# A change to a kernel

A Trainium2 kernel in raw Bass. Each change is traced through the code before it is run; then its result is given, and at the end why.

## The inputs

From the reference program:

~~~python
D_MODEL = 1024
BATCH = 1
SEQ = 512
DEPTH = 1
DEC_BATCH = 8
DEC_SEQ = 8
PAST_LEN = 1024
PAGE_SIZE = 128
GLA_HEADS = 4
GLA_DK = 64
GLA_DV = 128
GLA_GATE_RANK = 16
GLA_TAU = 16.0
GLA_CHUNK = 64
NSA_HEADS = 8
NSA_KV_HEADS = 2
NSA_GROUP = NSA_HEADS // NSA_KV_HEADS
NSA_HD = 64
CMP_LEN = 32
CMP_STRIDE = 16
SEL_BLOCK = 64
N_SEL = 8
WINDOW = 512
NSA_QBLOCK = 128
N_EXPERTS = 32
TOP_K = 4
D_EXPERT = 1024
SWIGLU_LIMIT = 7.0
SWIGLU_ALPHA = 1.702
MOE_BLOCK = 128
RMS_EPS = 1e-6
NEG_INF = -1e30
FORCE_SCORE = 1e4
GLA_QK_WIDTH = GLA_HEADS * GLA_DK
GLA_WIDTH = GLA_HEADS * GLA_DV
NSA_WIDTH = NSA_HEADS * NSA_HD
NSA_KV_WIDTH = 2 * NSA_KV_HEADS * NSA_HD
IN_SPLITS = (GLA_QK_WIDTH, GLA_QK_WIDTH, GLA_WIDTH, GLA_WIDTH, GLA_GATE_RANK,
             NSA_WIDTH, NSA_KV_WIDTH, NSA_KV_WIDTH, NSA_KV_WIDTH, 3 * NSA_HEADS)
D_IN = sum(IN_SPLITS)
MIX_WIDTH = GLA_WIDTH + NSA_WIDTH
kernel_name = "hymba_gla_nsa_moe_adaln_step"
~~~

The reference program's inputs, by name, type and shape:

~~~text
x_prompt: float32 [1, 512, 1024]
x_sample: float32 [8, 8, 1024]
c_prompt: float32 [1, 1024]
c_sample: float32 [8, 1024]
cache_cmp: float32 [1, 80, 128, 2, 2, 64]
cache_sel: float32 [1, 80, 128, 2, 2, 64]
state_win: float32 [1, 8, 512, 2, 2, 64]
state_gla: float32 [1, 8, 4, 64, 128]
page_table: int32 [8, 8]
w_ada: float32 [1, 1024, 6144]
b_ada: float32 [1, 6144]
g_mix: float32 [1, 1024]
g_ffn: float32 [1, 1024]
w_in: float32 [1, 1024, 2856]
w_a2: float32 [1, 16, 256]
b_a: float32 [1, 256]
g_gla: float32 [1, 128]
phi_pe: float32 [1, 2, 32, 64]
phi_w: float32 [1, 2, 2048, 64]
w_out: float32 [1, 1024, 1024]
w_router: float32 [1, 1024, 32]
b_router: float32 [1, 32]
w_gate: float32 [1, 32, 1024, 1024]
b_gate: float32 [1, 32, 1024]
w_up: float32 [1, 32, 1024, 1024]
b_up: float32 [1, 32, 1024]
w_down: float32 [1, 32, 1024, 1024]
b_down: float32 [1, 32, 1024]
g_final: float32 [1024]
~~~

## The kernel

This version passes the check below. Parts that the changes do not touch are left out, as marked.

~~~python
from contextlib import ExitStack
import numpy as np
import concourse.bass as bass
from concourse import mybir
F32 = mybir.dt.float32
F32R = mybir.dt.float32r
BF16 = mybir.dt.bfloat16
I32 = mybir.dt.int32
U32 = mybir.dt.uint32
ALU = mybir.AluOpType
ACT = mybir.ActivationFunctionType
AX = mybir.AxisListType
P = 128
D = 1024
KT = D // P
SEQ = 512
NSEQ, TS = 8, 8
NTOK = SEQ + NSEQ * TS
TILES = [(t * P, P) for t in range(SEQ // P)] + [(SEQ, NSEQ * TS)]
NT = len(TILES)
ST = NT - 1
PAST, PAGE = 1024, 128
GH, DK, DV, GRANK, CHUNK = 4, 64, 128, 16, 64
KVH, GRP, HD = 2, 4, 64
# ... lines 25 to 30 left out
ARENA = 53200
NEG = -1e30
C_GQ, C_GK, C_GV, C_GR = 0, 256, 512, 1024
C_GA = 1536
C_NQ = C_GA + GRANK
C_KC, C_KS, C_KW = C_NQ + 512, C_NQ + 768, C_NQ + 1024
C_NG = C_NQ + 1280
DIN = C_NG + 3 * KVH * GRP
NCH = 6
CW = DIN // NCH
# ... lines 41 to 46 left out
    cols, parts, at = {}, [], 0
# ... lines 48 to 81 left out
CONST_COLS, CONST_ARRAY, N_CONST_A, N_CONST_B = constants()
class Core:
    def __init__(self, nc, ctx, io):
        self.nc, self.ctx, self.io = nc, ctx, io
        self.arena_at = (nc.sbuf_base + 31) // 32 * 32
        self.arena = ctx.enter_context(nc.sbuf_tensor("arena", [P, ARENA], F32))
        self.psum = ctx.enter_context(nc.psum_tensor("banks", [P, 8, 512], F32))
        self.top = 0
        self.sems, self.carried = [], []
    def sem(self, name, carry=False):
        s = self.nc.alloc_semaphore(name=name)
        (self.carried if carry else self.sems).append(s)
        return s
# ... lines 95 to 100 left out
    def take(self, words):
        at = self.top
        self.top += (words + 7) // 8 * 8
        return self.arena[:, at:at + words]
    def const(self, name):
        at, n = CONST_COLS[name]
        return self.consts[:, at:at + n]
class Stack:
    def __init__(self, core, at, end, tensor=None):
        self.tensor, self.at, self.end = core.arena if tensor is None else tensor, at, end
    def take(self, words):
        at = self.at
        self.at += (words + 7) // 8 * 8
        assert self.at <= self.end, (self.at, self.end)
        return self.tensor[:, at:at + words]
def linker(engine, sem, count=None):
    count = [0] if count is None else count
    def link(ins):
        count[0] += 1
        ins.then_inc(sem, 1)
        engine.wait_ge(sem, count[0])
    return link
# ... lines 123 to 130 stand in the diff
    CH = KT * CW
    landing, low, high = (core.named(name, own.at + at * CH, n * CH)
                          for name, at, n in (("w_in_landing", 0, 3), ("w_in_low", 0, 3), ("w_in_high", 3, 2)))
    own.take(3 * CH)
    early = [core.arena[:, own.at + i * 4 * D:own.at + (i + 1) * 4 * D].rearrange("p (k n) -> p k n", k=2) for i in range(4)]
    own.take(2 * CH)
    hTh, hTl = (core.named(name, own.at + i * KT * NTOK, KT * NTOK).rearrange("p (k n) -> p k n", k=KT)
# ... lines 138 to 155 stand in the diff
    whigh_flat = [high[:, i * CH:(i + 1) * CH] for i in range(2)]
# ... lines 157 to 159 left out
    STEPS, HC = NCH * ST, CW // 2
    ORDER = [1, 0] + list(range(2, NCH))
    LATE = 2 * KT
# ... lines 163 to 168 stand in the diff
    s_win = [core.sem(f"win_in{i}") for i in range(3)]
# ... lines 170 to 175 left out
    s_one, s_rstd, s_xn, s_xT, s_xTa, s_xTd = (core.sem(n) for n in ("sumsq_filled", "rstd_ready", "x_normed", "normedT_ps", "normedT_by_act", "normedT_by_dve"))
    s_full, s_hh, s_hl = (core.sem(n) for n in ("modulated", "modulated_rounded", "modulated_split"))
    s_pj, s_pja, s_pjd = (core.sem(n) for n in ("proj_ps", "proj_by_act", "proj_by_dve"))
# ... lines 179 to 184 stand in the diff
    core.s_modout = core.sem("mod_out", carry=True)
    def loads_of(c):
        return c // 3 + (0 if c % 3 == 0 else 1)
    with nc.Block() as block:
        @block.sync
        def _(sp):
# ... lines 191 to 213 left out
            sp.dma_start(gT, io["g_mix"].rearrange("a (p k) -> (a p) k", k=KT)).then_inc(s_g, 16)
            for i in range(4):
                sp.dma_start(early[i], w_ada[:, 2 * i:2 * i + 2, 0:2 * D]).then_inc(s_early[i], 16)
            for a in range(2):
                sp.dma_start(wchunk[0][:, a * KT // 2:(a + 1) * KT // 2, :], w_in[:, a * KT // 2:(a + 1) * KT // 2, 0:CW]
                             ).then_inc(s_first[a], 16)
            for c in range(1, 3):
                load_w_in(c)
# ... lines 222 to 227 stand in the diff
                if i in place_of and place_of[i] + 2 < LATE:
# ... lines 229 to 243 left out
        def _(act):
# ... lines 245 to 263 left out
            for kt in range(KT):
                if kt % (KT // 2) == 0:
                    act.wait_ge(s_first[kt // (KT // 2)], 16)
                act.activation(whigh[0][:, kt, :].bitcast(F32R), wchunk[0][:, kt, :], ACT.Copy).then_inc(s_wh0, 1)
            for kt in range(KT):
                act.wait_ge(s_full, kt + 1)
                act.activation(hTh[:, kt, 0:SEQ].bitcast(F32R), hT[:, kt, 0:SEQ], ACT.Copy).then_inc(s_hh, 1)
            round_weights(1)
            def lower(n):
# ... lines 273 to 281 stand in the diff
                    act.wait_ge(s_pj, i + 1)
                    act.activation(proj[0:TILES[t][1], t, c * CW:(c + 1) * CW], ps[0:TILES[t][1], 4 + i % 4, 0:CW],
                                   ACT.Copy).then_inc(s_pja, 1)
                if t == ST - 1 and c + 2 < NCH:
                    round_weights(c + 2)
        @block.vector
        def _(dve):
# ... lines 289 to 298 left out
            def columns(t):
                t0, n = TILES[t]
                dve.wait_ge(s_xT, t + 1)
                dve.tensor_copy(hT[:, 4:8, t0:t0 + n], x_banks(t)[:, 1]).then_inc(s_xTd, 1)
# ... lines 303 to 350 left out
            def upper(n):
# ... lines 352 to 361 stand in the diff
                        for j in range(4):
                            rows = slice(32 * j, 32 * j + 9)
                            dve.tensor_tensor(mod[rows, b, :], mod[rows, b, :], ps[rows, ADA + b, :], ALU.add).then_inc(s_modcp, 1)
                if i % 2 == 1:
                    dve.wait_ge(s_pj, i + 1)
                    dve.tensor_copy(proj[0:TILES[t][1], t, c * CW:(c + 1) * CW],
                                    ps[0:TILES[t][1], 4 + i % 4, 0:CW]).then_inc(s_pjd, 1)
# ... lines 369 to 373 left out
        def _(pe):
            pe.wait_ge(s_const, 16)
            pe.wait_ge(s_silu, 1)
            cv = c9.rearrange("s (p k) -> s k p", k=KT)
# ... lines 378 to 415 left out
            columns = ident.rearrange("r (a h s) -> r h a s", a=2, h=2)[:, :, :, 0:9]
# ... lines 417 to 425 left out
            def samples(n):
# ... lines 427 to 432 left out
                pe.wait_ge(s_full, KT)
# ... lines 434 to 439 stand in the diff
                                         wchunk[c % 3][:, kt, h * HC:(h + 1) * HC], start=(kt == 0), stop=(kt == KT - 1))
                last.then_inc(s_sp, 1)
            def product(c, t, kt):
                t0, n = TILES[t]
                for j, (h, w) in enumerate(terms(c, kt)):
                    last = pe.matmul(ps[0:n, 4 + t, 0:CW], h[:, kt, t0:t0 + n].bitcast(F32R),
# ... lines 446 to 451 stand in the diff
                pe.wait_ge(s_wl0, kt + 1)
                pe.wait_ge(s_hl, kt + 1)
                for t in range(ST):
                    last = product(0, t, kt)
                    if kt == KT - 1:
                        last.then_inc(s_pj, 1)
            samples(1)
            for i in range(ST, STEPS):
                c, t = divmod(i, ST)
                if t == 0:
                    pe.wait_ge(s_wl, c)
# ... lines 463 to 469 stand in the diff
                    q = place_of[i]
# ... lines 471 to 520 stand in the diff
        return ps[0:n, bank, 256 * i:256 * i + 2 * n].rearrange("p (j n) -> p j n", j=2)
    def kt_at(t):
        bank, i = (6 + t // 2, t % 2) if t < ST else (4, 0)
        return ps[0:TILES[t][1], bank, 256 * i:256 * i + 256]
    def update_at(c):
        bank = (6 if c < CH // 2 else 0) + c % 2
        i = c % (CH // 2) // 2
        return ps[:, bank, 256 * i:256 * i + 256].rearrange("p (j v) -> p j v", j=2)
    def update_b_at(b):
        bank = (6 if b < NSEQ // 2 else 0) + b % (NSEQ // 2) // 2
        return ps[:, bank, 256 * (b % 2):256 * (b % 2) + 256].rearrange("p (j v) -> p j v", j=2)
    def out_at(t, e):
        bank, i = (2 + 2 * (t // 2) + e, t % 2) if t < ST else (4 + e, 0)
        return ps[0:TILES[t][1], bank, 256 * i:256 * i + 256].rearrange("p (j v) -> p j v", j=2)
    half = [slice(0, 64), slice(64, 128)]
# ... lines 536 to 546 stand in the diff
            sp.dma_start(core.page_no[0:1, 0:2 * NTILE], io["page_table"].rearrange("b n -> (b n)").unsqueeze(0)
                         ).then_inc(core.s_pageno, 16)
            for h in range(KVH):
                rows = slice(64 * h, 64 * h + 64)
# ... lines 551 to 577 left out
        def _(pool):
            pool.memset(att, 0.0).then_inc(s_zero, 1)
            pool.memset(qdb, 0.0).then_inc(s_zero, 1)
            pool.wait_ge(s_zero, 2)
            pool.memset(proj[64:P, ST, C_GV:C_GV + 512], 0.0).then_inc(s_zero, 1)
            pool.wait_ge(core.s_pageno, 16)
            pool.wait_ge(s_zero, 3)
            pool.memset(r4, 1.0).then_inc(s_zero, 1)
            for i, page in page_numbers(core, pool, 1, range(SLOTS // 2)):
# ... lines 587 to 627 stand in the diff
                    last = pe.transpose(kt_at(t)[:, j * P:(j + 1) * P], kend[:, j, t0:t0 + n], ident)
# ... lines 629 to 646 left out
            def outputs(t):
                pe.wait_ge(s_s, 2 * t + 1)
                for j in range(2):
# ... lines 650 to 653 left out
                    for i, r in enumerate(half):
                        c = 2 * t + i
                        if c > 0:
                            for e in range(2):
                                last = pe.matmul(out_at(t, e)[r, j, :], qd[half[e], j, CHUNK * c:CHUNK * (c + 1)],
                                                 st[half[e], c - 1, j, :], start=False, stop=True)
                if t % 2 == 1:
# ... lines 661 to 668 stand in the diff
            for c in range(0, CH // 2):
# ... lines 670 to 707 left out
        def _(act):
            link = linker(act, s_act)
            def move_queries(t):
                t0, n = TILES[t]
# ... lines 712 to 737 stand in the diff
                act.wait_ge(s_ktp, p + 2)
                act.activation(kt[:, 2 * p:2 * p + 2, :].rearrange("p t n -> p (t n)"), ps[:, 6 + p, :], ACT.Copy).then_inc(s_kt, 1)
# ... lines 740 to 747 left out
            for p in range(2):
                act.wait_ge(s_o, p + 2)
                for e in range(2):
                    dst = mix[:, 2 * p:2 * p + 2, 0:512].rearrange("p t (j e v) -> p e t j v", j=2, e=2)[:, e]
                    act.activation(dst, ps[:, 2 + 2 * p + e, :].rearrange("p (t j v) -> p t j v", t=2, j=2),
                                   ACT.Copy).then_inc(s_osb, 1)
        @block.vector
        def _(dve):
            link = linker(dve, s_dve)
# ... lines 757 to 812 stand in the diff
                diag = qdb[:, j].rearrange("p b (c n) -> p (b c) n", n=TS)[:, 0::NSEQ + 1, :]
                last = dve.tensor_copy(diag, qd[:, j, SEQ:NTOK].rearrange("p (b n) -> p b n", n=TS))
            last.then_inc(s_qdb, 1)
            def masked(t, m, count):
                dve.wait_ge(s_atp, count)
                n = TILES[t][1]
                for e in range(2):
                    if t < ST:
                        dst, src = att[:, e, t:t + 2], ps[:, e + t, :].rearrange("p (t j n) -> p t j n", t=2, j=2)
                        dst, src = dst.rearrange("p t j n -> p (t j) n"), src.rearrange("p t j n -> p (t j) n")
                        rep = 4
                    else:
                        dst, src, rep = att[0:n, e, t, :, 0:n], att_at(t, e), 2
# ... lines 826 to 828 left out
            def state_step(c):
                dve.wait_ge(s_u, 3 + c % 2 + CH // 2 * (c // (CH // 2)))
                dst = st[:, c] if c < CH - 1 else end_state
                if c == 0:
                    dve.tensor_copy(dst, update_at(0)).then_inc(s_s, 1)
                    return
                dve.wait_ge(s_s, c)
                for j in range(2):
# ... lines 837 to 843 stand in the diff
            for c in range(CH // 2, CH):
                state_step(c)
            def sum_of_squares(t0, n, rows, osb, count):
                dve.wait_ge(s_osb, osb)
                if count > 1:
                    dve.wait_ge(s_ssq, count - 1)
                o = mix[0:rows, t0:t0 + n, 0:512]
                q = sq[0:rows, 0:512 * n].rearrange("p (t d) -> p t d", t=n)
                dve.tensor_tensor(q, o, o, ALU.mult).then_inc(s_sq, 1)
                dve.wait_ge(s_sq, count)
                dve.reduce_sum(r4[0:rows, 0, t0:t0 + n, :], q.rearrange("p t (h v) -> p t h v", h=GH), AX.X).then_inc(s_ssq, 1)
# ... lines 855 to 865 stand in the diff
            sum_of_squares(ST, 1, 64, 2, 1)
            dve.wait_ge(s_dec, 1)
            for i in range(2):
                bank = (6, 0)[i]
# ... lines 870 to 879 left out
    own = Stack(core, 0, core.z_consts)
    core.phi = own.take(2 * GAPS * P).rearrange("p (c l n) -> p c l n", c=2, l=GAPS)
    early = own.take(SLOTS // 2 * 512).rearrange("p (u n) -> p u n", u=SLOTS // 2)
    core.pages = [early[:, i, :] for i in range(SLOTS // 2)]
    core.pe_in = own.take(P)
    core.page_no = own.take(64).bitcast(I32)
    core.r4 = own.take(2 * GH * NT).rearrange("p (a t h) -> p a t h", a=2, t=NT)
    core.s_phi, core.s_pageno = (core.sem(n, carry=True) for n in ("phi_in", "page_numbers_in"))
    core.s_page = [[core.sem(f"page_in{i}_{u}", carry=True) for u in range(2)] for i in range(SLOTS)]
# ... lines 889 to 895 left out
def compress(core):
    nc, io, ps = core.nc, core.io, core.psum
    proj, ident = core.proj, core.const("ident")
    own = Stack(core, core.z0, core.z1)
    NB = NCMP_S
    core.kc = own.take((NSEQ + 1) * NB).rearrange("p (s n) -> p s n", n=NB)
    core.vc = own.take((NSEQ + 1) * P).rearrange("p (s n) -> p s n", n=P)
    kc, vc = core.kc, core.vc
    core.z_att = own.at
    phi, pe_in = core.phi, core.pe_in
    late = own.take(SLOTS // 2 * 512).rearrange("p (u n) -> p u n", u=SLOTS // 2)
    core.pages = pages = core.pages + [late[:, i, :] for i in range(SLOTS // 2)]
# ... lines 908 to 942 left out
    s_norm, s_sq, s_ssq, s_ln, s_rs = (core.sem(n) for n in ("gla_normed", "gla_squared", "gla_sumsq", "gla_log", "gla_rstd"))
    r4, mix = core.r4, core.mix
    sq = own.take(2 * 512).rearrange("p (t d) -> p t d", t=2)
    with nc.Block() as block:
# ... lines 947 to 1009 left out
        def _(act):
# ... lines 1011 to 1021 left out
            def finish(half):
                for c, dst in enumerate((kc, vT)):
# ... lines 1024 to 1030 left out
                    if half == 0:
                        act.activation(dst[:, NSEQ, 0:NCMP_P], whole[:, 0, c, SUB_P:SUB_P + NCMP_P], ACT.Identity,
                                       bias=pe_bias).then_inc(s_vt if c else s_kc, 1)
# ... lines 1034 to 1051 left out
        def _(dve):
# ... lines 1053 to 1060 left out
            def finish_mix(t):
                n = TILES[t][1]
                o = mix[0:n, t, 0:512]
# ... lines 1064 to 1070 stand in the diff
                    o = mix[:, ST - 2:ST, 0:512]
                    dve.tensor_tensor(sq, o, o, ALU.mult).then_inc(s_sq, 1)
                if n == 5:
                    dve.wait_ge(s_sq, 1)
                    dve.reduce_sum(r4[:, 0, ST - 2:ST, :], sq.rearrange("p t (h v) -> p t h v", h=GH), AX.X).then_inc(s_ssq, 1)
# ... lines 1076 to 1088 left out
    core.z_past = core.z1 - 4 * PAST // PAGE * 256 - 64
    top = Stack(core, core.z_past, core.z1)
    core.table = top.take(64).bitcast(I32)
    core.sel = top.take(4 * PAST // PAGE * 256).rearrange("p (u k n) -> p u k n", u=4, k=PAST // PAGE)
    core.win = core.proj[:, 0:ST, 0:SEQ // P * 256].rearrange("p u (k n) -> p u k n", k=SEQ // P)
    core.s_table = core.sem("table2_in", carry=True)
    more = core.feat.rearrange("p i n -> p (i n)")[:, GQF * NTOK:GQF * NTOK + 2 * SEQ // P * 256]
    core.more_win = more.rearrange("p (u k n) -> p u k n", u=2, k=SEQ // P)
    core.s_sel = [core.sem(f"sel_in{i}", carry=True) for i in range(HELD)]
    core.s_win = [core.sem(f"old_win_in{i}", carry=True) for i in range(HELD)]
# ... lines 1099 to 1116 left out
def prompt_attention(core):
    nc, io, ps = core.nc, core.io, core.psum
    proj, feat, mix, ident, kc, vc = core.proj, core.feat, core.mix, core.const("ident"), core.kc, core.vc
    past_buffers(core)
    own = Stack(core, core.z_att, core.z_past)
    core.gates = own.take(NT * 24).rearrange("p (t n) -> p t n", t=NT)
    core.identb = own.take(P // 2).bitcast(BF16)
    core.maskb = own.take((P + 256 + 8 + 8 * NCMP_P) // 2).bitcast(BF16)
    core.z_samp = own.at
# ... lines 1126 to 1138 left out
    SC = HD ** -0.5
    NR = 5
    BACK, TURN, OUT, CMP = 4, 5, 7, 3 * P
    s_zero, s_prep, s_ge = core.sem("prompt_kzc_zeroed"), core.sem("prompt_prep"), core.sem("gates_exp")
# ... lines 1143 to 1380 left out
    at = core.z1 - 2 * PAST // PAGE * 256
    wout1 = core.arena[:, at:core.z1].rearrange("p (k n) -> p k n", k=KT)
    return wout0, wout1, y0
def sample_attention(core):
    nc, io, ps = core.nc, core.io, core.psum
    proj, feat, mix, ident, kc, vc = core.proj, core.feat, core.mix, core.const("ident"), core.kc, core.vc
    gates, identb, maskb = core.gates, core.identb, core.maskb
    own = Stack(core, core.z_samp, core.z1 - 4 * PAST // PAGE * 256 - 64)
# ... lines 1389 to 1393 left out
    NU, SC = NSEQ // 2, HD ** -0.5
# ... lines 1395 to 1408 left out
    core.nsa_d = nsa_d = nc.dram_tensor("nsa_rows", [KVH, GRP, NSEQ, TS, HD], F32).ap()
# ... lines 1410 to 1412 left out
    core.wout0, core.wout1, core.y0 = output_buffers(core)
    wout0, wout1, y0 = core.wout0, core.wout1, core.y0
    core.s_right = [core.sem(f"w_out_right_in{a}", carry=True) for a in range(2)]
# ... lines 1416 to 1423 left out
    s_zero, s_q, s_gd, s_gr = (core.sem(n) for n in ("qs_zeroed", "qs_ready", "gates_out", "gate_rows_in"))
    s_tr, s_ea, s_ed = core.sem("tr_ps"), core.sem("tr_by_act"), core.sem("tr_by_dve")
    s_cs, s_mc, s_ec, s_fs, s_fc = (core.sem(n) for n in ("cmp_scores", "cmp_max", "cmp_exp", "fresh_scores", "fresh_copied"))
# ... lines 1427 to 1430 left out
    core.s_rout = s_rout = [core.sem(f"res_out{u}", carry=True) for u in range(2)]
# ... lines 1432 to 1769 left out
    own = Stack(core, 0, words, core.named("routing", core.z_consts - words, words))
    core.xg = own.take(D)
    core.row_of, core.weight_of = own.take(NSLOT).bitcast(I32), own.take(NSLOT)
    core.tokens, core.none = own.take(1).bitcast(I32), own.take(1).bitcast(I32)
    core.blocks = own.take(NSLOT + 5).bitcast(I32)
    core.eye, core.unit = own.take(P), own.take(1)
    core.s_xg = core.sem("rows_gathered", carry=True)
# ... lines 1777 to 1782 left out
    over, one4, first, oidx, at_over = core.over, core.one4, core.first, core.oidx, core.at_over
# ... lines 1784 to 1794 left out
    pool.indirect_dma_start(core.xg, None, core.h2_d, bass.IndirectOffsetOnAxis(ap=core.tokens.bitcast(U32), axis=0),
                            bounds_check=NTOK - 1, oob_is_err=False).then_inc(core.s_xg, 16)
def output_and_router(core):
    nc, io, ps = core.nc, core.io, core.psum
    x, mix, ident = core.x, core.mix, core.const("ident")
    routing_tables(core)
    own = Stack(core, core.pf, core.z1)
    core.gate2 = own.take(2 * D).rearrange("p (w n) -> p w n", w=2)
    core.z_moe = own.at
# ... lines 1804 to 1808 left out
    core.w, core.mats, core.s_w = expert_weights(core)
    late = Stack(core, core.z_late, ARENA - N_SPLIT)
    core.at_row = at_row = late.take(NT * TOPK * P).rearrange("p (t j r) -> p t j r", t=NT, j=TOPK)
    core.at_over = at_over = late.take(NT * TOPK * 2 * OVER).rearrange("p (t j w k) -> p t j w k", t=NT, j=TOPK, w=2)
    core.tabf = late.take(NSLOT)
    core.oh = oh = late.take(NT * TOPK * NE).rearrange("p (t j e) -> p t j e", t=NT, j=TOPK)
    core.starts = late.take(NT * TOPK * NE).rearrange("p (t j e) -> p t j e", t=NT, j=TOPK)
    core.wn, core.over, core.one4, core.first, core.oidx = (
        late.take(NT * TOPK).rearrange("p (t j) -> p t j", t=NT) for _ in range(5))
    core.ostart, core.token, core.slots = late.take(NE), late.take(NT), late.take(OVER)
# ... lines 1819 to 1990 left out
            def ranks(t):
                m = TILES[t][1] if t < NT else P
                if t < NT:
                    pe.wait_ge(s_ohr, t + 1)
                if t == 0:
                    pe.wait_ge(s_wb, 1)
                elif t < NT:
                    pe.wait_ge(s_took, t)
                terms = [(onesb[0:TILES[q][1], 0:m], q) for q in range(min(t, NT))]
                if t < NT:
                    terms.append((beforeb[0:m, 0:m], t))
                for i, (w, q) in enumerate(terms):
                    last = pe.matmul(ps[0:m, 3 if t < NT else 7, t * NE:(t + 1) * NE], w, selb[0:TILES[q][1], q, :],
                                     start=(i == 0), stop=(i == len(terms) - 1))
                last.then_inc(s_rk, 1)
# ... lines 2006 to 2535 left out
            def sigmoid(k):
                act.wait_ge(s_g, k + 1)
                if is_zero(k):
                    act.wait_ge(core.s_begun, 16 * ST)
                act.activation(s, g, ACT.Sigmoid, scale=ALPHA).then_inc(s_sig, 1)
# ... lines 2541 to 2731 left out
def kernel(**inputs):
# ... lines 2733 to 2736 left out
    for name in INPUTS:
        a = np.ascontiguousarray(inputs[name])
        arrays["in_" + name] = a
        io[name] = nc.dram_tensor("in_" + name, a.shape, mybir.dt.from_np(a.dtype), kind="ExternalInput").ap()
    arrays["consts"] = CONST_ARRAY
    io["consts"] = nc.dram_tensor("consts", CONST_ARRAY.shape, F32, kind="ExternalInput").ap()
    for i, shape in enumerate(OUTPUTS):
        io[f"out_{i}"] = nc.dram_tensor(f"out_{i}", shape, F32, kind="ExternalOutput").ap()
# ... lines 2745 to 2747 left out
~~~

## The check

Each version is built for the chip and then run in the instruction-level simulator with its race detector on. The run must end, and the outputs must be finite and agree with the reference within bounds. A version can fail by a data race, a semaphore race, a deadlock, NaN or inf, wrong values, a read of memory that it has not written, or a refusal by the build. The simulator fills memory that was never written with NaN and refuses most reads of bytes that still belong to an earlier tile.

## Change 1, to the kernel above

~~~diff
--- before.py
+++ after.py
@@ -123,8 +123,15 @@
 def bcast(ap, dim, n):
     shape = list(ap.shape)
     return ap.unsqueeze(dim).to_broadcast(shape[:dim] + [n] + shape[dim:])
+def gate_buffers(core):
+    own = Stack(core, core.z0, core.z0 + 2 * KT * CW)
+    core.e1, core.e2, core.cum, core.kend = (own.take(2 * NTOK).rearrange("p (j n) -> p j n", j=2) for _ in range(4))
+    core.dec = own.take(32).rearrange("p (j c) -> p j c", j=2)
+    core.z_gla = own.at
 def project(core):
     nc, io, ps = core.nc, core.io, core.psum
+    gate_buffers(core)
+    e1, e2, cum, kend, dec = core.e1, core.e2, core.cum, core.kend, core.dec
     mod, proj, x, consts = core.mod, core.proj, core.x, core.consts
     ident = core.const("ident")
     own = Stack(core, core.z0, ARENA)
@@ -138,18 +145,21 @@
                 for i, name in enumerate(("hT_high", "hT_low")))
     own.take(2 * KT * NTOK)
     hS = core.named("sample_rows", own.at, KT * (NTOK - SEQ)).rearrange("p (k n) -> p k n", k=KT)
+    after_x = Stack(core, own.at + KT * (NTOK - SEQ), own.at + 2 * D)
+    rankT, scan, wa2 = (after_x.take(n) for n in (NTOK, NTOK, 256))
     tmp = own.take(2 * D).rearrange("p (a n) -> p a n", a=2)
     scT = own.take(KT * 9).rearrange("p (k n) -> p k n", k=KT)
     shiftT, scaleT = (core.named(name, own.at + i * KT * 9, KT * 9).rearrange("p (k n) -> p k n", k=KT)
                       for i, name in enumerate(("shift_columns", "scale_columns")))
     own.take(2 * KT * 9)
-    gT, stat = own.take(KT), own.take(2 * NT)
+    gT, stat, ba, ggla = own.take(KT), own.take(2 * NT), own.take(2), own.take(DV)
     pr = core.proj_flat
     c9, cexp, junk = pr[0:9, 0:D], pr[0:9, D:2 * D], pr[:, 2 * D:3 * D]
     hT = core.named("hT_full", core.pf + 3 * D, KT * NTOK).rearrange("p (k n) -> p k n", k=KT)
     low0 = [core.named(f"first_low{i}", core.pf + at, 4 * CW).rearrange("p (k n) -> p k n", k=4)
             for i, at in enumerate((ST * DIN - 4 * CW, NT * DIN - 4 * CW))]
     late = [core.arena[:, i * 2 * D:(i + 1) * 2 * D] for i in range(2)]
+    sigm = [core.arena[:, ST * D + 512 * i:ST * D + 512 * (i + 1)] for i in range(2)]
     wflat = [landing[:, i * CH:(i + 1) * CH] for i in range(3)]
     wchunk = [w.rearrange("p (k n) -> p k n", k=KT) for w in wflat]
     wlow_flat = [low[:, i * CH:(i + 1) * CH] for i in range(3)]
@@ -163,6 +173,9 @@
     place_of = {ST + 9 * q // 8: q for q in range(LATE)}
     step_of = {q: i for i, q in place_of.items()}
     C_PS, ADA, XT = 0, 1, 4
+    GATED = 4
+    assert C_GA + GRANK <= GATED * CW
+    GATE = ST * GATED
     s_const, s_c, s_x, s_b, s_g = (core.sem(n) for n in ("const_in", "c_in", "x_in", "b_ada_in", "g_mix_in"))
     s_early = [core.sem(f"ada_early_in{i}") for i in range(4)]
     s_late = [core.sem(f"ada_late_in{i}") for i in range(2)]
@@ -179,6 +192,10 @@
     s_wh, s_wl = core.sem("w_in_rounded"), core.sem("w_in_split")
     s_sp, s_spa, s_spd = core.sem("samples_ps"), core.sem("samples_by_act"), core.sem("samples_by_dve")
     s_wh0, s_wl0 = core.sem("first_w_in_rounded"), core.sem("first_w_in_split")
+    s_gw, s_scan = core.sem("gate_weights_in"), core.sem("scan_and_gain_in")
+    s_ga, s_gac, s_z, s_zc = (core.sem(n) for n in ("gate_rank_ps", "gate_rank_copied", "gate_ps", "gate_copied"))
+    s_l, s_lg, s_cum, s_df = (core.sem(n) for n in ("softplus", "log_gate", "cum_ready", "to_end"))
+    s_sig, s_gr, s_gate = (core.sem(n) for n in ("r_sigmoid", "r_gated", "gate_ready"))
     s_dve, s_act = core.sem("dve_p1"), core.sem("act_p1")
     core.s_const = s_const
     core.mod_d = nc.dram_tensor("modulation", [9, 6 * D], F32).ap()
@@ -222,6 +239,12 @@
             sp.dma_start(core.consts[:, N_CONST_A:], io["consts"][:, N_CONST_A:N_CONST_A + N_CONST_B]).then_inc(s_rest, 16)
             load_late(0)
             load_late(1)
+            sp.wait_ge(s_xT, NT)
+            sp.dma_start(wa2[0:GRANK, :], io["w_a2"].rearrange("a r n -> (a r) n")).then_inc(s_gw, 16)
+            with nc.allow_non_contiguous_dma(reason="256 biases, one per partition"):
+                sp.dma_start(ba, io["b_a"].rearrange("a (j p) -> p (a j)", j=2)).then_inc(s_gw, 16)
+            sp.dma_start(ggla, io["g_gla"].to_broadcast([P, DV])).then_inc(s_scan, 16)
+            sp.dma_start(scan, io["consts"][:, N_CONST_A + N_CONST_B:]).then_inc(s_scan, 16)
             for i in range(ST, STEPS):
                 if i % ST == 0 and i // ST + 2 < NCH:
                     load_w_in(i // ST + 2)
@@ -273,9 +296,43 @@
                 c = ORDER[n]
                 act.wait_ge(s_sp, n + 1)
                 act.activation(proj[0:64, ST, c * CW:c * CW + HC], ps[0:64, n % 2, 0:HC], ACT.Copy).then_inc(s_spa, 1)
+            def sigmoid(t):
+                n = TILES[t][1]
+                act.wait_ge(s_pja, ST * GATED // 2)
+                act.wait_ge(s_pjd, ST * GATED // 2)
+                act.wait_ge(s_spa, GATED)
+                act.wait_ge(s_spd, GATED)
+                if t >= 2:
+                    act.wait_ge(s_gr, t - 1)
+                act.activation(sigm[t % 2][0:n, :], proj[0:n, t, C_GR:C_GR + 512], ACT.Sigmoid).then_inc(s_sig, 1)
+            def softplus():
+                act.wait_ge(s_zc, 4)
+                link(act.activation(e1, e2, ACT.Abs))
+                link(act.activation(e1, e1, ACT.Exp, scale=-1.0))
+                act.activation(e1, e1, ACT.Ln, bias=core.const("one")).then_inc(s_l, 1)
+            def decays():
+                g16 = 1.0 / 16.0
+                act.wait_ge(s_cum, 2)
+                act.wait_ge(s_pj, ST * (NCH - 1))
+                act.activation(e1, cum, ACT.Exp, scale=g16)
+                act.activation(e2, cum, ACT.Exp, scale=-g16)
+                act.activation(dec[:, :, 0:8], cum[:, :, CHUNK - 1:SEQ:CHUNK], ACT.Exp, scale=g16)
+                act.activation(dec[:, :, 8:16], cum[:, :, SEQ + TS - 1:NTOK:TS], ACT.Exp, scale=g16)
+                act.wait_ge(s_df, 1)
+                act.activation(kend, kend, ACT.Exp, scale=g16)
             lower(0)
             for i in range(STEPS):
                 c, t = divmod(i, ST)
+                if i == GATE + 1:
+                    softplus()
+                if i == GATE + 2:
+                    sigmoid(0)
+                    sigmoid(1)
+                if i == GATE + 4:
+                    decays()
+                if i == GATE + 6:
+                    for q in range(2, NT):
+                        sigmoid(q)
                 if t == 2 and c + 1 < NCH:
                     lower(c + 1)
                 if i % 2 == 0:
@@ -352,10 +409,58 @@
                 c = ORDER[n]
                 dve.wait_ge(s_sp, n + 1)
                 dve.tensor_copy(proj[0:64, ST, c * CW + HC:(c + 1) * CW], ps[64:128, n % 2, 0:HC]).then_inc(s_spd, 1)
+            def copy_ranks():
+                dve.wait_ge(s_ga, ST)
+                dve.tensor_copy(rankT[0:GRANK, 0:SEQ], ps[0:GRANK, 0, :]).then_inc(s_gac, 1)
+                dve.wait_ge(s_ga, NT)
+                dve.tensor_copy(rankT[0:GRANK, SEQ:NTOK], ps[0:GRANK, 1, 0:NTOK - SEQ]).then_inc(s_gac, 1)
+            def copy_logits():
+                dve.wait_ge(s_gw, 32)
+                dve.wait_ge(s_z, 1)
+                dve.tensor_scalar(e2[:, 0, 0:SEQ], ps[:, 0, :], ba[:, 0:1], None, ALU.add).then_inc(s_zc, 1)
+                for j in range(2):
+                    dve.wait_ge(s_z, 3)
+                    dve.tensor_scalar(e2[:, j, SEQ:NTOK], ps[:, 1, j * 64:j * 64 + 64], ba[:, j:j + 1], None, ALU.add
+                                      ).then_inc(s_zc, 1)
+                dve.wait_ge(s_z, 4)
+                dve.tensor_scalar(e2[:, 1, 0:SEQ], ps[:, 0, :], ba[:, 1:2], None, ALU.add).then_inc(s_zc, 1)
+            def gate_values(t):
+                n = TILES[t][1]
+                r = proj[0:n, t, C_GR:C_GR + 512]
+                r4 = r.rearrange("p (h v) -> p h v", h=GH)
+                dve.wait_ge(s_sig, t + 1)
+                dve.tensor_tensor(r, r, sigm[t % 2][0:n, :], ALU.mult).then_inc(s_gr, 1)
+                dve.wait_ge(s_gr, t + 1)
+                dve.tensor_tensor(r4, r4, bcast(ggla[0:n, :], 1, GH), ALU.mult).then_inc(s_gate, 1)
+            def cumulate():
+                dve.wait_ge(s_l, 1)
+                dve.scalar_tensor_tensor(e2, e2, 0.0, e1, ALU.min, ALU.subtract).then_inc(s_lg, 1)
+                dve.wait_ge(s_lg, 1)
+                for j in range(2):
+                    dve.tensor_tensor_scan(cum[:, j, :], scan, e2[:, j, :], 0.0, ALU.mult, ALU.add).then_inc(s_cum, 1)
+                dve.wait_ge(s_cum, 2)
+                dve.wait_ge(s_pj, ST * (NCH - 1))
+                for a, b, c in ((0, SEQ, CHUNK), (SEQ, NTOK, TS)):
+                    cv = cum[:, :, a:b].rearrange("p j (c n) -> p j c n", n=c)
+                    last = dve.tensor_tensor(kend[:, :, a:b].rearrange("p j (c n) -> p j c n", n=c),
+                                             cv[:, :, :, c - 1:c].to_broadcast([P, 2, (b - a) // c, c]), cv, ALU.subtract)
+                last.then_inc(s_df, 1)
             upper(0)
             rest_of_weights(1)
             for i in range(STEPS):
                 c, t = divmod(i, ST)
+                if i == GATE:
+                    copy_ranks()
+                    copy_logits()
+                if i == GATE + 2:
+                    dve.wait_ge(s_scan, 32)
+                    cumulate()
+                if i == GATE + 4:
+                    gate_values(0)
+                    gate_values(1)
+                if i == GATE + 6:
+                    for q in range(2, NT):
+                        gate_values(q)
                 if i == STEPS - 1:
                     dve.wait_ge(s_mod, 2)
                     for b in (1, 2):
@@ -434,6 +539,8 @@
                 if n >= 2:
                     pe.wait_ge(s_spa, n - 1)
                     pe.wait_ge(s_spd, n - 1)
+                if n == NCH - 1:
+                    pe.wait_ge(s_zc, 4)
                 for kt in range(KT):
                     for h in range(2):
                         last = pe.matmul(ps[64 * h:64 * h + 64, n % 2, 0:HC], hS[:, kt, :],
@@ -446,6 +553,24 @@
                                      w.bitcast(F32R), start=(kt == 0 and j == 0),
                                      stop=(kt == KT - 1 and j == 2))
                 return last
+            def ranks():
+                pe.wait_ge(s_pja, ST * GATED // 2)
+                pe.wait_ge(s_pjd, ST * GATED // 2)
+                pe.wait_ge(s_spa, GATED + 1)
+                pe.wait_ge(s_spd, GATED + 1)
+                for t, (t0, n) in enumerate(TILES):
+                    at = ps[0:GRANK, 0, t0:t0 + n] if t < ST else ps[0:GRANK, 1, 0:n]
+                    pe.transpose(at, proj[0:n, t, C_GA:C_GA + GRANK], ident[0:n, 0:n]).then_inc(s_ga, 1)
+            def logits(j):
+                pe.wait_ge(s_gac, 2)
+                pe.wait_ge(s_gw, 32)
+                if j == 1:
+                    pe.wait_ge(s_zc, 1)
+                pe.matmul(ps[:, 0, :], wa2[0:GRANK, j * P:(j + 1) * P], rankT[0:GRANK, 0:SEQ], start=True, stop=True).then_inc(s_z, 1)
+            def sample_logits():
+                for j in range(2):
+                    pe.matmul(ps[:, 1, j * 64:j * 64 + 64], wa2[0:GRANK, j * P:(j + 1) * P], rankT[0:GRANK, SEQ:NTOK],
+                              start=True, stop=True).then_inc(s_z, 1)
             for kt in range(KT):
                 if kt == KT - 1:
                     samples(0)
@@ -463,7 +588,14 @@
                 if t == 2 and c + 1 < NCH:
                     samples(c + 1)
                 pe.wait_ge(s_pja if i % 2 == 0 else s_pjd, (i - 4) // 2 + 1)
+                if i == GATE + 1:
+                    logits(0)
+                    sample_logits()
                 for kt in range(KT):
+                    if kt == KT // 2 and i == GATE:
+                        ranks()
+                    if kt == KT // 2 and i == GATE + 1:
+                        logits(1)
                     last = product(c, t, kt)
                 last.then_inc(s_pj, 1)
                 if i in place_of:
@@ -471,50 +603,49 @@
                     pe.wait_ge(s_late[q % 2], 16 * (q // 2 + 1))
                     last = modulation(q // 2, 1 + q % 2, late[q % 2])
                     last.then_inc(s_lateused if q < LATE - 1 else s_mod, 1)
-QN, KSF, KWF, GQF, GKF, GAF, NF = 0, 4, 5, 6, 8, 10, 11
+QN, KSF, KWF, GQF, GAF, NF = 0, 4, 5, 6, 10, 11
 def gla(core):
     nc, io, ps = core.nc, core.io, core.psum
     proj, feat, mix = core.proj, core.feat, core.mix
     ident = core.const("ident")
-    own = Stack(core, core.z0, core.z1 - 2 * DV - NSEQ * 2 * DV)
+    own = Stack(core, core.z_gla, core.z1 - 2 * DV - NSEQ * 2 * DV)
     CH = SEQ // CHUNK
-    scan = own.take(NTOK)
-    e1, e2, cum, qd, kinv, kend = (own.take(2 * NTOK).rearrange("p (j n) -> p j n", j=2) for _ in range(6))
+    e1, e2, cum, kend, dec = core.e1, core.e2, core.cum, core.kend, core.dec
+    qd, kinv = (own.take(2 * NTOK).rearrange("p (j n) -> p j n", j=2) for _ in range(2))
     sq = cum.rearrange("p j n -> p (j n)")[:, 0:1024]
     kt = own.take(NT * 256).rearrange("p (t n) -> p t n", t=NT)
     att = own.take(NT * GH * P).rearrange("p (e t j n) -> p e t j n", e=2, t=NT, j=2)
     qdb = own.take(2 * NSEQ * 64).rearrange("p (j b n) -> p j b n", j=2, b=NSEQ)
     st = own.take((CH - 1) * 2 * DV).rearrange("p (c j v) -> p c j v", c=CH - 1, j=2)
     kb = own.take(NSEQ * 256).rearrange("p (b n) -> p b n", b=NSEQ)
-    wa2, ba, dec, ggla = own.take(256), own.take(2), own.take(32).rearrange("p (j c) -> p j c", j=2), own.take(DV)
     top = Stack(core, own.end, core.z1)
     ss = top.take(NSEQ * 2 * DV).rearrange("p (b j v) -> p b j v", b=NSEQ, j=2)
     end_state = top.take(2 * DV).rearrange("p (j v) -> p j v", j=2)
-    gate = mix[:, :, 512:1024]
     page_buffers(core)
     r4 = core.r4
     maskp = core.const("gla_p").bitcast(I32)
     masks = core.const("gla_s").bitcast(I32)
-    s_wa, s_in, s_ss = core.sem("gate_weights_in"), core.sem("gla_in"), core.sem("state_in")
+    s_ss = core.sem("state_in")
     s_out = core.s_state_out = core.sem("state_out", carry=True)
-    s_zero, s_ga, s_gac = (core.sem(n) for n in ("gla_zeroed", "gate_rank_ps", "gate_rank_copied"))
-    s_ft, s_fc, s_fa, s_fd, s_fcd = (core.sem(n) for n in ("feat_ps", "keys_ps", "feat_by_act", "feat_by_dve", "keys_by_dve"))
-    s_z, s_zc, s_l, s_cum, s_e, s_df, s_ke = (core.sem(n) for n in ("gate_ps", "gate_copied", "softplus", "cum_ready", "decays", "to_end", "end_decay"))
-    s_e1, s_qd, s_kinv, s_qdb = (core.sem(n) for n in ("query_decay", "q_decayed", "k_decayed", "q_by_seq"))
+    s_zero = core.sem("gla_zeroed")
+    s_qk, s_ft, s_fa, s_fd = (core.sem(n) for n in ("gla_qk_ps", "feat_ps", "feat_by_act", "feat_by_dve"))
+    s_qd, s_kinv, s_qdb = (core.sem(n) for n in ("q_decayed", "k_decayed", "q_by_seq"))
     s_kend, s_ktp, s_kt = (core.sem(n) for n in ("kend_ready", "kt_ps", "kt_ready"))
     s_atp, s_att, s_u, s_s, s_o = (core.sem(n) for n in ("att_ps", "att_ready", "upd_ps", "state_ready", "o_ps"))
     s_kb, s_ub, s_dec, s_sb = (core.sem(n) for n in ("kb_ready", "updb_ps", "stateb_decayed", "stateb_ready"))
-    s_osb, s_sq, s_ssq, s_er, s_gate = (core.sem(n) for n in ("o_copied", "o_squared", "o_sumsq", "r_sigmoid", "gate_ready"))
+    s_osb, s_sq, s_ssq = (core.sem(n) for n in ("o_copied", "o_squared", "o_sumsq"))
     s_dve, s_act = core.sem("dve_p2"), core.sem("act_p2")
     core.s_kvout = core.sem("kv_stored", carry=True)
     core.n_kvout = 0
     def queries(bank, t0, n, h, e):
         q = ps[64 * e:64 * e + 64, bank, :].rearrange("p (i n) -> p i n", i=4)
         return feat[64 * h:64 * h + 64, QN + e:QN + GRP:2, t0:t0 + n], q[:, 2 * h:2 * h + 2, 0:n]
-    KEYS = [(4, 0, 0), (4, 1, 0), (6, 0, 1), (6, 1, 1), (5, 0, 2)]
-    def keys_at(t):
-        bank, i, _ = KEYS[t]
-        return ps[:, bank, 256 * i:256 * i + 256].rearrange("p (j n) -> p j n", j=2)
+    PAIRS = [(0, 2 * P), (2 * P, 2 * P), (SEQ, NTOK - SEQ)]
+    def qk_at(p, k):
+        bank, at, n = (2 * p + k, 0, PAIRS[p][1]) if p < 2 else (5, 256 + 128 * k, PAIRS[p][1])
+        return ps[:, bank, at:at + 2 * n].rearrange("p (j n) -> p j n", j=2)
+    def feature_banks(t):
+        return (4, 5) if t % 2 == 0 else (6, 7)
     def att_at(t, e):
         bank, i = (e + 2 * (t // 2), t % 2) if t < ST else (4 + e, 0)
         n = TILES[t][1]
@@ -536,11 +667,6 @@
     with nc.Block() as block:
         @block.sync
         def _(sp):
-            sp.dma_start(wa2[0:GRANK, :], io["w_a2"].rearrange("a r n -> (a r) n")).then_inc(s_wa, 16)
-            with nc.allow_non_contiguous_dma(reason="256 biases, one per partition"):
-                sp.dma_start(ba, io["b_a"].rearrange("a (j p) -> p (a j)", j=2)).then_inc(s_wa, 16)
-            sp.dma_start(ggla, io["g_gla"].to_broadcast([P, DV])).then_inc(s_in, 16)
-            sp.dma_start(scan, io["consts"][:, N_CONST_A + N_CONST_B:]).then_inc(s_in, 16)
             sp.dma_start(ss, io["state_gla"].rearrange("a b (j e) d v -> (a e d) (b j) v", e=2)
                          .rearrange("p (b j) v -> p b j v", j=2)).then_inc(s_ss, 16)
             sp.wait_ge(core.s_modout, 64)
@@ -587,41 +713,38 @@
                 load_page(core, pool, 1, i, page)
         @block.tensor
         def _(pe):
-            for t, (t0, n) in enumerate(TILES):
-                at = ps[0:GRANK, 6, t0:t0 + n] if t < ST else ps[0:GRANK, 7, 0:n]
-                pe.transpose(at, proj[0:n, t, C_GA:C_GA + GRANK], ident[0:n, 0:n]).then_inc(s_ga, 1)
+            def queries_and_keys(p):
+                t0, n = PAIRS[p]
+                for k, c in enumerate((C_GQ, C_GK)):
+                    for j in range(2):
+                        for t in range(NT):
+                            a, m = TILES[t]
+                            if t0 <= a < t0 + n:
+                                last = pe.transpose(qk_at(p, k)[:, j, a - t0:a - t0 + m], proj[0:m, t, c + j * P:c + (j + 1) * P],
+                                                    ident[0:m, 0:m])
+                last.then_inc(s_qk, 1)
             def features(t):
                 t0, n = TILES[t]
                 pj = proj[0:n, t, :]
+                first, second = feature_banks(t)
                 if t >= 2:
                     pe.wait_ge(s_fa, 4 * (t - 1))
                 for i in range(4):
-                    last = pe.transpose(ps[:, 2 * (t % 2), i * P:i * P + n], pj[:, C_NQ + i * P:C_NQ + (i + 1) * P],
-                                        ident[0:n, 0:n])
+                    last = pe.transpose(ps[:, first, i * P:i * P + n], pj[:, C_NQ + i * P:C_NQ + (i + 1) * P], ident[0:n, 0:n])
                 last.then_inc(s_ft, 1)
                 if t >= 2:
                     pe.wait_ge(s_fd, t - 1)
-                for i, c in enumerate((C_KS, C_KW, C_GQ, C_GQ + P)):
-                    last = pe.transpose(ps[:, 2 * (t % 2) + 1, i * P:i * P + n], pj[:, c:c + P], ident[0:n, 0:n])
+                for i, c in enumerate((C_KS, C_KW)):
+                    last = pe.transpose(ps[:, second, i * P:i * P + n], pj[:, c:c + P], ident[0:n, 0:n])
                 last.then_inc(s_ft, 1)
-                if t >= 2:
-                    pe.wait_ge(s_zc, 4)
-                for j in range(2):
-                    last = pe.transpose(keys_at(t)[:, j, 0:n], pj[:, C_GK + j * P:C_GK + (j + 1) * P], ident[0:n, 0:n])
-                if t in (1, 3, 4):
-                    last.then_inc(s_fc, 1)
             features(0)
-            pe.wait_ge(s_gac, 2)
-            pe.wait_ge(s_wa, 32)
-            for j in range(2):
-                w = wa2[0:GRANK, j * P:(j + 1) * P]
-                pe.matmul(ps[:, 6 + j, :], w, feat[0:GRANK, GAF, 0:SEQ], start=True, stop=True).then_inc(s_z, 1)
-                pe.matmul(ps[:, 5, j * 64:j * 64 + 64], w, feat[0:GRANK, GAF, SEQ:NTOK],
-                          start=True, stop=True).then_inc(s_z, 1)
+            for p in range(3):
+                queries_and_keys(p)
             for t in range(1, NT):
                 features(t)
             pe.wait_ge(s_kend, 1)
-            pe.wait_ge(s_fcd, 3)
+            pe.wait_ge(s_fa, 4 * NT)
+            pe.wait_ge(s_fd, NT)
             for t in (ST, 0, 1, 2, 3):
                 t0, n = TILES[t]
                 for j in range(2):
@@ -661,8 +784,6 @@
                     last.then_inc(s_o, 1)
             pe.wait_ge(s_qd, 1)
             pe.wait_ge(s_kinv, 1)
-            pe.wait_ge(s_fa, 4 * NT)
-            pe.wait_ge(s_fd, NT)
             for t in range(ST):
                 scores(t)
             pe.wait_ge(s_kt, 2)
@@ -712,26 +833,9 @@
                 act.wait_ge(s_ft, 2 * t + 1)
                 for h in range(KVH):
                     for e in range(2):
-                        act.activation(*queries(2 * (t % 2), t0, n, h, e), ACT.Copy).then_inc(s_fa, 1)
-            act.activation(gate[:, 0:ST, :], proj[:, 0:ST, C_GR:C_GR + 512], ACT.Sigmoid)
-            act.activation(gate[0:64, ST, :], proj[0:64, ST, C_GR:C_GR + 512], ACT.Sigmoid).then_inc(s_er, 1)
-            move_queries(0)
-            act.wait_ge(s_zc, 4)
-            link(act.activation(e1, e2, ACT.Abs))
-            link(act.activation(e1, e1, ACT.Exp, scale=-1.0))
-            act.activation(e1, e1, ACT.Ln, bias=core.const("one")).then_inc(s_l, 1)
-            move_queries(1)
-            move_queries(2)
-            act.wait_ge(s_cum, 2)
-            g16 = 1.0 / 16.0
-            act.activation(e1, cum, ACT.Exp, scale=g16).then_inc(s_e1, 1)
-            act.wait_ge(s_df, 1)
-            act.activation(kend, kend, ACT.Exp, scale=g16).then_inc(s_ke, 1)
-            act.activation(e2, cum, ACT.Exp, scale=-g16).then_inc(s_e, 1)
-            act.activation(dec[:, :, 0:8], cum[:, :, CHUNK - 1:SEQ:CHUNK], ACT.Exp, scale=g16)
-            act.activation(dec[:, :, 8:16], cum[:, :, SEQ + TS - 1:NTOK:TS], ACT.Exp, scale=g16).then_inc(s_e, 1)
-            move_queries(3)
-            move_queries(4)
+                        act.activation(*queries(feature_banks(t)[0], t0, n, h, e), ACT.Copy).then_inc(s_fa, 1)
+            for t in range(NT):
+                move_queries(t)
             act.wait_ge(s_ktp, 1)
             act.activation(kt[0:64, ST, :], kt_at(ST), ACT.Copy).then_inc(s_kt, 1)
             for p in range(2):
@@ -757,56 +861,25 @@
             def move_rest(t):
                 t0, n = TILES[t]
                 dve.wait_ge(s_ft, 2 * t + 2)
-                dve.tensor_copy(feat[:, 4:8, t0:t0 + n],
-                                ps[:, 2 * (t % 2) + 1, :].rearrange("p (i n) -> p i n", i=4)[:, :, 0:n]).then_inc(s_fd, 1)
-            def move_keys(t0, n, count):
-                bank = KEYS[t0][0]
-                dve.wait_ge(s_fc, count)
-                if n == 2:
-                    dst = feat[:, GKF:GKF + 2, t0 * P:(t0 + 2) * P].rearrange("p j (t n) -> p t j n", t=2)
-                    dve.tensor_copy(dst, ps[:, bank, :].rearrange("p (t j n) -> p t j n", t=2, j=2)).then_inc(s_fcd, 1)
-                else:
-                    dve.tensor_copy(feat[:, GKF:GKF + 2, SEQ:NTOK], keys_at(ST)[:, :, 0:64]).then_inc(s_fcd, 1)
-            dve.wait_ge(s_ga, ST)
-            dve.tensor_copy(feat[0:GRANK, GAF, 0:SEQ], ps[0:GRANK, 6, :]).then_inc(s_gac, 1)
-            dve.wait_ge(s_ga, NT)
-            dve.tensor_copy(feat[0:GRANK, GAF, SEQ:NTOK], ps[0:GRANK, 7, 0:64]).then_inc(s_gac, 1)
+                dve.tensor_copy(feat[:, KSF:KSF + 2, t0:t0 + n],
+                                ps[:, feature_banks(t)[1], 0:2 * P].rearrange("p (i n) -> p i n", i=2)[:, :, 0:n]).then_inc(s_fd, 1)
+            def columns(p):
+                return slice(PAIRS[p][0], PAIRS[p][0] + PAIRS[p][1])
             move_rest(0)
-            for j in range(2):
-                dve.wait_ge(s_z, 2 * j + 1)
-                dve.tensor_scalar(e2[:, j, 0:SEQ], ps[:, 6 + j, :], ba[:, j:j + 1], None, ALU.add).then_inc(s_zc, 1)
-            dve.wait_ge(s_z, 4)
-            for j in range(2):
-                dve.tensor_scalar(e2[:, j, SEQ:NTOK], ps[:, 5, j * 64:j * 64 + 64], ba[:, j:j + 1], None, ALU.add).then_inc(s_zc, 1)
+            for p in range(3):
+                dve.wait_ge(s_qk, p + 1)
+                last = dve.tensor_tensor(kend[:, :, columns(p)], qk_at(p, 1), kend[:, :, columns(p)], ALU.mult)
+            last.then_inc(s_kend, 1)
             move_rest(1)
-            move_keys(0, 2, 1)
-            dve.wait_ge(s_er, 1)
-            dve.tensor_tensor(gate[:, 0:ST, :], gate[:, 0:ST, :], proj[:, 0:ST, C_GR:C_GR + 512], ALU.mult).then_inc(s_gate, 1)
-            dve.tensor_tensor(gate[0:64, ST, :], gate[0:64, ST, :], proj[0:64, ST, C_GR:C_GR + 512], ALU.mult).then_inc(s_gate, 1)
-            dve.wait_ge(s_l, 1)
-            dve.wait_ge(s_in, 32)
-            link(dve.scalar_tensor_tensor(e2, e2, 0.0, e1, ALU.min, ALU.subtract))
-            for j in range(2):
-                dve.tensor_tensor_scan(cum[:, j, :], scan, e2[:, j, :], 0.0, ALU.mult, ALU.add).then_inc(s_cum, 1)
-            dve.wait_ge(s_cum, 2)
-            for a, b, c in ((0, SEQ, CHUNK), (SEQ, NTOK, TS)):
-                cv = cum[:, :, a:b].rearrange("p j (c n) -> p j c n", n=c)
-                last = dve.tensor_tensor(kend[:, :, a:b].rearrange("p j (c n) -> p j c n", n=c),
-                                         cv[:, :, :, c - 1:c].to_broadcast([P, 2, (b - a) // c, c]), cv, ALU.subtract)
-            last.then_inc(s_df, 1)
+            for p in range(3):
+                last = dve.scalar_tensor_tensor(qd[:, :, columns(p)], qk_at(p, 0), DK ** -0.5, e1[:, :, columns(p)], ALU.mult, ALU.mult)
+            last.then_inc(s_qd, 1)
             move_rest(2)
+            for p in range(3):
+                last = dve.tensor_tensor(kinv[:, :, columns(p)], qk_at(p, 1), e2[:, :, columns(p)], ALU.mult)
+            last.then_inc(s_kinv, 1)
             move_rest(3)
-            move_keys(2, 2, 2)
             move_rest(4)
-            move_keys(4, 1, 3)
-            dve.wait_ge(s_fd, NT)
-            dve.wait_ge(s_fcd, 3)
-            dve.wait_ge(s_ke, 1)
-            dve.tensor_tensor(kend, kend, feat[:, GKF:GKF + 2, :], ALU.mult).then_inc(s_kend, 1)
-            dve.wait_ge(s_e1, 1)
-            dve.scalar_tensor_tensor(qd, feat[:, GQF:GQF + 2, :], DK ** -0.5, e1, ALU.mult, ALU.mult).then_inc(s_qd, 1)
-            dve.wait_ge(s_e, 1)
-            dve.tensor_tensor(kinv, feat[:, GKF:GKF + 2, :], e2, ALU.mult).then_inc(s_kinv, 1)
             dve.wait_ge(s_zero, 3)
             dve.wait_ge(s_qd, 1)
             for j in range(2):
@@ -837,7 +910,6 @@
                     last = dve.scalar_tensor_tensor(dst[:, j, :], st[:, c - 1, j, :], dec[:, j, c:c + 1], update_at(c)[:, j, :],
                                                     ALU.mult, ALU.add)
                 last.then_inc(s_s, 1)
-            dve.wait_ge(s_e, 2)
             for c in range(CH // 2):
                 state_step(c)
             masked(ST, masks[0:64, :], 5)
@@ -855,11 +927,6 @@
             def decay_states():
                 d = dec[:, :, 8:16].rearrange("p j b -> p b j")
                 dve.tensor_tensor(ss, ss, bcast(d, 3, DV), ALU.mult).then_inc(s_dec, 1)
-            dve.wait_ge(s_gate, 2)
-            g4 = gate[:, 0:ST, :].rearrange("p t (h v) -> p t h v", h=GH)
-            dve.tensor_tensor(g4, g4, bcast(bcast(ggla, 1, GH), 1, ST), ALU.mult)
-            g4 = gate[0:64, ST, :].rearrange("p (h v) -> p h v", h=GH)
-            dve.tensor_tensor(g4, g4, bcast(ggla[0:64, :], 1, GH), ALU.mult)
             dve.wait_ge(s_o, 1)
             decay_states()
             dve.wait_ge(s_zero, 4)
@@ -1064,7 +1131,7 @@
                 o4 = o.rearrange("p (h v) -> p h v", h=GH)
                 dve.tensor_tensor(o4, o4, bcast(r4[0:n, 1, t, :], 2, DV), ALU.mult).then_inc(s_norm, 1)
                 dve.wait_ge(s_norm, t + 1)
-                dve.tensor_tensor(o, o, mix[0:n, t, 512:1024], ALU.mult)
+                dve.tensor_tensor(o, o, proj[0:n, t, C_GR:C_GR + 512], ALU.mult)
             for n in range(1, FIRST, 2):
                 evacuate(dve, n, dve.tensor_copy).then_inc(s_trd, 1)
                 if n == 3:
~~~

### Trace

1. Hunks in order.
   - `gate_buffers`: e1, e2, cum, kend and dec at `z0`, inside the landing area; `z_gla` follows.
   - `project` buffers: rankT, scan, wa2 after `sample_rows`; `ba`, `ggla` appended; `sigm` at arena words 4096 to 5120.
   - Constants `GATED = 4`, `GATE = 16`; new semaphores.
   - SP: four small loads after `s_xT`.
   - ACT: `sigmoid`, `softplus`, `decays` at i = 17, 18, 20, 22.
   - DVE: `copy_ranks`, `copy_logits`, `cumulate`, `gate_values` at i = 16, 18, 20, 22.
   - PE: `ranks`, `logits`, `sample_logits` on banks 0 and 1; `samples(5)` waits `s_zc` 4.
   - `gla`: gate work removed; `qk_at` on banks 0 to 3 and 5; features on banks (4,5) and (6,7); DVE reads q and k straight from PSUM.
   - `compress`: the gate is read from `proj[..., C_GR:]`.

2. Placement of the gate buffers. DIN = 1552 + 1280 + 24 = 2856, CW = 476, CH = 3808. Words from z0: e1 0–1152, e2 1152–2304, cum 2304–3456, kend 3456–4608, dec 4608–4640. Slot 0 (0–3808) last serves chunk 3, slot 1 chunk 4. Are they written while weights are still live? The e2 write waits `s_z` 1, which comes from a matmul issued after product 15, and the skill says matmuls complete in program order. Both kend and dec wait `s_pj` 20, which is the end of chunk 4. No chunk 6 is loaded. The overlap closes.

3. Other placements. `after_x` takes 576 + 576 + 256 = 1408 of 2048 − 512 = 1536 words. The region aliases `tmp`; the loads wait `s_xT` = NT, after the last transposes. `sigm` sits in 4096–5120, beside `late` (0–4096). The lines that define `x` and z0 are left out, so the enlarged stack total cannot be formed; growth there is 136 words. `core.const("one")` is now read in `project`; whether it lies in the first constant load, or ACT waits `s_rest`, is also in left-out lines.

4. Semaphore walk, i = 14 to 20. `ranks` in the middle of product 16 waits `s_pja` 8, `s_pjd` 8, `s_spa` 5, `s_spd` 5. ACT copies 0, 2, ..., 14 and DVE copies 1, ..., 15 give the eights; `lower(4)` at i = 14 gives `s_spa` 5. DVE at i = 16 takes `s_ga` 4 and 5, then waits `s_z` 1, 3, 3, 4. PE at 17 issues `logits(0)` (1), `sample_logits` (3), then in mid-product `logits(1)` after `s_zc` 1 (4). `samples(5)` at i = 18 waits `s_zc` 4, which DVE has issued by then. The place of `rest_of_weights` in the DVE loop is left out; nothing printed closes a cycle.

5. `cumulate` at DVE i = 18 waits `s_pj` 20 before copy 19. Can PE reach product 19? Product 18 needs `s_pja` 8 and product 19 needs `s_pjd` (19−4)//2+1 = 8, both earlier. It also waits `s_l` from ACT i = 17, and ACT needs only `s_zc` 4. ACT `decays` at 20 waits `s_cum` 2, `s_pj` 20 and `s_df` 1, all from DVE i = 18. No deadlock here.

6. Sigmoids. `sigmoid(2)` waits `s_gr` 1 from `gate_values(0)` at DVE i = 20; `sigmoid(4)` waits `s_gr` 3 from `gate_values(2)`, which waits `s_sig` 3. They alternate and finish. Columns 1024 to 1536 lie in chunks 0 to 3 (up to 1904), covered by the 8/8/4/4 waits.

7. Banks 0 and 1 in `project`. `copy_ranks` reads bank 0 after `s_ga` 4 while PE writes bank 1. `logits(0)` waits `s_gac` 2. Bank 1 logits are read only after `s_z` 3, when both sample matmuls are done. `logits(1)` waits `s_zc` 1. `samples(5)` uses bank 5 % 2 = 1 after `s_zc` 4. Every pair is ordered by bank.

8. Banks in `gla`. `feature_banks(0)` = (4, 5): K features of tile 0 go to bank 5, columns 0–256. `qk_at(2, k)` = `(5, 256 + 128 * k, ...)` with 2n = 128: bank 5, columns 256–384 and 384–512, all 128 partitions. So the sample queries and keys share bank 5 with tiles 0, 2 and 4. Is each use ordered?

9. PE issues `features(0)`, then `for p in range(3): queries_and_keys(p)` with no wait at all. DVE does `dve.wait_ge(s_ft, 2)` and reads bank 5 in `move_rest(0)`. Nothing makes `queries_and_keys(2)` wait `s_fd` 1. Sixteen transposes of p = 0 and 1 stand between, which is a delay and not an order.

10. Next, `features(2)` writes bank 5 columns 0–256. Its waits are `s_fa` 4 (ACT, tile 0) and `s_fd` 1 (`move_rest(0)`). DVE, after `move_rest(0)`, reads `qk_at(2, 1)` for kend, then `qk_at(2, 0)` for qd, then `qk_at(2, 1)` again for kinv. Neither the kend nor the qd read is awaited: `s_kend` is waited only after `features(4)`, and `s_qd` later still. `features(4)` waits `s_fd` 3, set by `move_rest(2)` before the kinv reads, so the kinv read of bank 5 is unordered with it.

11. Could disjoint columns save it? The Trainium skill's PSUM page says that a TensorE write and a VectorE read of one bank × quadrant collide even at disjoint columns, with wrong data or an error. All four quadrants are touched here. The earlier layout kept this order: keys of a bank were signalled once the bank was complete, and `features(2)` waited `s_zc` 4 before bank 6. No equivalent wait remains for bank 5.

12. Rest of `gla`. Banks 0 to 3 are read by DVE only after `s_qk` p + 1, and scores wait `s_qd` and `s_kinv`. `kt_at` on 4, 6 and 7 waits `s_fa` 20 and `s_fd` 5. Each DVE product has one PSUM tensor operand, which is legal. The gate in `proj` 1024–1536 is untouched by the memset of 512–1024 and by `core.win` (0–1024).

13. Weighing. Project-side order holds as printed, with "one" and z0 unseen. The concrete fault is bank 5 in `gla`: PE writes and DVE reads with no order, at three places. Values by column would be right, so the forecast is a reported PSUM bank conflict; the remaining doubt is whether the detector judges by order or by actual overlap in time.

Verdict before the run: it fails with a data race (chance of passing: 27 in 100).

### Result

The version failed with a data race.

~~~text
PsumBankConflict: PSUM bank conflict (core 0): DVE READ(banks) and the earlier PE WRITE(banks) both use PSUM bank 5, partitions 0-31, and nothing orders them: the earlier instruction is PE instruction #867 and engine DVE is only synchronized with PE instructions through #847.
Prior Instruction I-1662 :  PE Matmult out=[dt.float32@banks_set+3008:[[4096, 128], [1, 64]]] in=[dt.float32@arena_set+6656:[[53200, 64], [1, 64]], dt.float32@arena_set+19912:[[53200, 64], [1, 128]]] start_tensor_calc=True stop_tensor_calc=True is_transpose=True tile_size=(64, 128) tile_position=(0, 0)  update:S[gla_qk_ps]++1
Current Instruction I-1956 : DVE TensorCopy wait:S[feat_ps]>=2 out=[dt.float32@arena_set+49088:[[53200, 128], [576, 2], [1, 128]]] in=[dt.float32@banks_set+2560:[[4096, 128], [1, 256]]]  update:S[feat_by_dve]++1
~~~

## Trying a fix

Step 9 found it: PE #867 is the `s_qk` transpose of `queries_and_keys(2)` (offset 3008: bank 5, column 448), unordered with `move_rest(0)`. Sharing bank 7 for all KS/KW features gives sample queries and keys bank 5, curing step 10's places too.

~~~diff
--- before.py
+++ after.py
@@ -646,5 +646,5 @@
         return ps[:, bank, at:at + 2 * n].rearrange("p (j n) -> p j n", j=2)
     def feature_banks(t):
-        return (4, 5) if t % 2 == 0 else (6, 7)
+        return (4 if t % 2 == 0 else 6), 7
     def att_at(t, e):
         bank, i = (e + 2 * (t // 2), t % 2) if t < ST else (4 + e, 0)
@@ -733,6 +733,6 @@
                     last = pe.transpose(ps[:, first, i * P:i * P + n], pj[:, C_NQ + i * P:C_NQ + (i + 1) * P], ident[0:n, 0:n])
                 last.then_inc(s_ft, 1)
-                if t >= 2:
-                    pe.wait_ge(s_fd, t - 1)
+                if t >= 1:
+                    pe.wait_ge(s_fd, t)
                 for i, c in enumerate((C_KS, C_KW)):
                     last = pe.transpose(ps[:, second, i * P:i * P + n], pj[:, c:c + P], ident[0:n, 0:n])
~~~

Bank 5 is written only by `queries_and_keys(2)` until after `s_qd` and `s_kinv`. Bank 7 alternates: `features(t)` waits `s_fd` t, which `move_rest(t - 1)` gives after `s_ft` 2t, so no cycle arises. DVE's products wait only `s_qk`, whose last count needs just `s_fd`-free work. Space is unchanged. The risk is a second fault in left-out lines of `gla` or `compress` that this one hid. Chance of passing: 82 in 100.

The patched version passed the check.

The run confirms the bank change and the new waits together, in the simulator; the patched version was not run on a chip. It cures the fault: bank 5 is left to the sample queries and keys while DVE reads them. It gives up the two-bank alternation for `C_KS` and `C_KW`: each `features(t)` from t = 1 now waits for `move_rest(t - 1)` before its second group. The printed code shows no other place to mend.

## Why change 1 failed

The rule is by bank × quadrant, not by column: the Trainium skill's PSUM page says that a TensorE write and a VectorE read there collide even at disjoint columns. Before the change, the features used banks 0 to 3, and the keys in banks 4 to 6 were signalled to DVE by `s_fc` only once their bank was complete; `s_zc` 4 guarded the reuse of the logits' banks. A chip could be harmed whenever the two accesses overlap: that page reports error 1004 and wrong data read.

The trace in hindsight. Step 9 decided it, and the run reports the pair that it found. One detail of step 5 is false: it says that `s_cum` 2, `s_pj` 20 and `s_df` 1 all come from DVE i = 18, but `s_pj` 20 comes from PE at the end of product 19. Step 5 itself shows that PE reaches product 19, so its finding of no deadlock stands. Step 10's two further conflicts hold in the code and are not shown by the run; the patched version removes them, since `features(2)` and `features(4)` no longer write bank 5. Step 13's doubt, order or actual overlap, is settled by "nothing orders them". Steps 3 and 4 left the stack total, `core.const("one")` and `rest_of_weights` to left-out lines. The patched version leaves that code unchanged and passes, so those doubts close: the stack total by the `assert` in `Stack.take` when the version is built, the other two for the simulator only.

To carry over. When TensorE writes are moved into the unused columns of a PSUM bank that another engine still reads, list every write and read of that bank on both engines. For each pair with one access from each engine and a shared quadrant, find a wait, a chain of waits and queue order, or an all-engine barrier that orders it; disjoint columns give no order.
